# A change to a kernel

A Trainium2 kernel in Tile for eight cores. Each change is traced through the code before it is run; then its result is given, and at the end why.

## The inputs

From the reference program:

~~~python
D_MODEL = 1024
BATCH = 1
SEQ = 256
DEPTH = 2
MIX_WIDTH = D_MODEL
DN_HEAD_DIM = 128
DN_WIDTH = D_MODEL // 2
DN_HEADS = DN_WIDTH // DN_HEAD_DIM
SB_HEAD_DIM = 64
SB_WIDTH = MIX_WIDTH - DN_WIDTH
SB_HEADS = SB_WIDTH // SB_HEAD_DIM
CONV_K = 4
CHUNK = 64
SB_BLOCK = 128
D_FF = 2816
N_EXPERTS = 8
TOP_K = 2
D_FF_EXPERT = 3584
N_DENSE = (DEPTH + 1) // 2
N_MOE = DEPTH // 2
EPS = 1e-6
IN_SPLITS = (DN_WIDTH, DN_WIDTH, DN_WIDTH, DN_WIDTH, DN_HEADS, DN_HEADS, SB_WIDTH, SB_WIDTH, SB_WIDTH)
P_IN = sum(IN_SPLITS)
kernel_name = "hybrid_deltanet_stickbreaking_moe"
_drawn_inputs = setup_float32
def setup_float32(seed: int = 0) -> dict:
    key = jax.random.key(0)
    ks = jax.random.split(key, 19)
    def normal(k, shape, scale):
        return jax.random.normal(k, shape, jnp.float32) * scale
    def gain(k, shape):
        return 1.0 + 0.05 * jax.random.normal(k, shape, jnp.float32)
    x = normal(ks[0], (BATCH, SEQ, D_MODEL), 1.0)
    norm_mix_pre = gain(ks[1], (DEPTH, D_MODEL))
    norm_mix_post = gain(ks[2], (DEPTH, D_MODEL))
    norm_ffn_pre = gain(ks[3], (DEPTH, D_MODEL))
    norm_ffn_post = gain(ks[4], (DEPTH, D_MODEL))
    w_in = normal(ks[5], (DEPTH, D_MODEL, P_IN), D_MODEL ** -0.5)
    conv_w = normal(ks[6], (DEPTH, CONV_K, 3 * DN_WIDTH), CONV_K ** -0.5)
    dn_a_log = jnp.log(jax.random.uniform(ks[7], (DEPTH, DN_HEADS), jnp.float32, 1.0, 16.0))
    dt = jnp.exp(jax.random.uniform(ks[8], (DEPTH, DN_HEADS), jnp.float32, math.log(1e-3), math.log(1e-1)))
    dn_dt_bias = dt + jnp.log(-jnp.expm1(-dt))
    dn_norm_w = gain(ks[9], (DEPTH, DN_HEAD_DIM))
    sb_norm_w = gain(ks[10], (DEPTH, SB_HEAD_DIM))
    w_out = normal(ks[11], (DEPTH, MIX_WIDTH, D_MODEL), MIX_WIDTH ** -0.5)
    ffn_w_gate = normal(ks[12], (N_DENSE, D_MODEL, D_FF), D_MODEL ** -0.5)
    ffn_w_up = normal(ks[13], (N_DENSE, D_MODEL, D_FF), D_MODEL ** -0.5)
    ffn_w_down = normal(ks[14], (N_DENSE, D_FF, D_MODEL), D_FF ** -0.5)
    router_w = normal(ks[15], (N_MOE, D_MODEL, N_EXPERTS), D_MODEL ** -0.5)
    moe_w_gate = normal(ks[16], (N_MOE, N_EXPERTS, D_MODEL, D_FF_EXPERT), D_MODEL ** -0.5)
    moe_w_up = normal(ks[17], (N_MOE, N_EXPERTS, D_MODEL, D_FF_EXPERT), D_MODEL ** -0.5)
    moe_w_down = normal(ks[18], (N_MOE, N_EXPERTS, D_FF_EXPERT, D_MODEL), D_FF_EXPERT ** -0.5)
    return {"x": x, "norm_mix_pre": norm_mix_pre, "norm_mix_post": norm_mix_post,
            "norm_ffn_pre": norm_ffn_pre, "norm_ffn_post": norm_ffn_post, "w_in": w_in,
            "conv_w": conv_w, "dn_a_log": dn_a_log, "dn_dt_bias": dn_dt_bias, "dn_norm_w": dn_norm_w,
            "sb_norm_w": sb_norm_w, "w_out": w_out, "ffn_w_gate": ffn_w_gate, "ffn_w_up": ffn_w_up,
            "ffn_w_down": ffn_w_down, "router_w": router_w, "moe_w_gate": moe_w_gate,
            "moe_w_up": moe_w_up, "moe_w_down": moe_w_down}
def setup_float32(seed=0):
    import zlib
    import numpy as np
    out = dict(_drawn_inputs(seed))
    spreads = {}
    factors = {}
    for name, (base, spread) in spreads.items():
        noise = np.random.default_rng([zlib.crc32(name.encode()), seed]).standard_normal(out[name].shape)
        drawn = base * np.exp(spread * noise) if base else spread * noise
        out[name] = __import__('jax').numpy.asarray(drawn.astype(out[name].dtype))
    for name, factor in factors.items():
        out[name] = (out[name] * factor).astype(out[name].dtype)
    return out
def setup_inputs():
    return {k: jnp.asarray(v).astype(jnp.bfloat16) for k, v in setup_float32(0).items()}
~~~

## The kernel

This version passes the check below. Parts that the changes do not touch are left out, as marked.

~~~python
import math
from concourse import mybir
import concourse.bass as bass
from concourse.kernels.custom_comms.mesh import tile_mesh_einops_device
A = mybir.AluOpType
F = mybir.ActivationFunctionType
BF = mybir.dt.bfloat16
HF = mybir.dt.float16
FP = mybir.dt.float32
I32 = mybir.dt.int32
SYNC = mybir.DependencyInfo(mybir.DependencyClass.Sync, mybir.DependencyReason.DATA)
MESH = ("core_a", "core_b", "hbm")
GROUPS = [list(range(8))]
# ... lines 14 to 17 left out
FF = 3584
HSCALE = 1.0 / 16.0
def input_shard_spec():
    return {
# ... lines 22 to 25 left out
        "moe_w_up": (None, MESH, None, None),
        "moe_w_down": (None, MESH, None, None),
    }
class Kernel:
    def __init__(self, tc, ins, outs):
        self.tc, self.nc, self.ins, self.out = tc, tc.nc, ins, outs[0]
        self.uid = 0
    def nm(self, base):
        self.uid += 1
        return f"{base}_{self.uid}"
    TAGS = {
        "xn": "A4", "part": "A4", "hc": "A4", "xs": "B4", "rr": "B4", "junkx": "D4", "junky": "send", "xo": "recv",
        "lq": "gM", "rq": "ek", "rbt": "zr", "rb": "za", "yw": "eB", "xw": "Di", "ez": "ekn", "xw2": "zr", "yw2": "za",
        "yr": "kn", "nt": "sp_",
    }
    def sb(self, tag, shape, dt, pool=None):
        return (pool or self.mix).tile(shape, dt, name=self.nm(tag), tag=self.TAGS.get(tag, tag) if pool is None else tag)
    def ps(self, shape=(128, 512), dt=FP):
        return self.psum.tile(list(shape), dt, name=self.nm("ps"), tag="ps")
    def mm(self, out, lhsT, rhs, start, stop):
        return self.nc.tensor.matmul(out, lhsT, rhs, start=start, stop=stop)
    def warm(self, n, rhs):
        k, cols = rhs.partition_size(), rhs.free_size()
        for _ in range(n):
            self.mm(self.scr[:, 0:cols], self.ident16[0:k], rhs, True, True)
    def act(self, out, in_, func, **kw):
        return self.nc.scalar.activation(out=out, in_=in_, func=func, **kw)
    def tt(self, out, a, b, op, eng=None):
        return (eng or self.nc.vector).tensor_tensor(out=out, in0=a, in1=b, op=op)
    def ts(self, out, a, s1, s2, op0, op1=None, eng=None):
        kw = dict(out=out, in0=a, scalar1=s1, scalar2=s2, op0=op0)
        if op1 is not None:
            kw["op1"] = op1
        return (eng or self.nc.vector).tensor_scalar(**kw)
    def stt(self, out, a, s, b, op0, op1):
        return self.nc.vector.scalar_tensor_tensor(out=out, in0=a, scalar=s, in1=b, op0=op0, op1=op1)
    def cp(self, out, in_, eng=None):
        return (eng or self.nc.vector).tensor_copy(out=out, in_=in_)
    def a2a(self, out, in_):
        tile_mesh_einops_device(self.tc, out, in_, rearrange="R p S f -> S p R f", replica_groups=GROUPS)
    def ag(self, out, in_):
# ... lines 67 to 86 stand in the diff
        self.pref.append((lambda: ap, self.ins["moe_w_down"][0, 0][k * 128:(k + 1) * 128, :]))
    def slots(self, tags, ups, downs):
        half = FF // 2
        ts = [self.big.tile([128, half * ups + 1024 * downs], BF, name=self.nm("slot"), tag=t) for t in tags]
        for t in ts:
            for i in range(ups):
                self.put_up(t[:, half * i:half * i + half])
        for t in ts:
            for i in range(downs):
                self.put_down(t[:, half * ups + 1024 * i:half * ups + 1024 * i + 1024])
    def queue_late(self, pool):
        downs, self.pref = self.pref, []
        for i in range(len(self.late_up)):
            self.put_up(pool.tile([128, FF // 2], BF, name=f"mul{i}")[:])
        self.pref += downs
# ... lines 102 to 104 left out
        wd = self.ins["moe_w_down"][0, 0]
        for c in range(0, 8, 2):
            t = pool.tile([128, n, 256], BF, name=f"mdl{c}")
            self.mdl.append(t)
            self.pref.append((lambda t=t: t[:], wd[(28 - n) * 128:, 128 * c:128 * c + 256].rearrange("(f p) n -> p f n", p=128)))
    def prefetch(self, n, anchor=None):
        for _ in range(min(n, len(self.pref))):
            dst, src = self.pref.pop(0)
            i = self.nc.sync.dma_start(out=dst(), in_=src)
            if anchor is not None:
                self.tc.add_manual_dep(i.ins, anchor.ins.name, SYNC, reason="prefetch pacing")
    def load_win(self, l, extra=lambda: None, late=0):
        nc, big = self.nc, self.big
        w = self.big.tile([128, 8, 578], BF, name=f"win{l}", tag="win")
        src = self.ins["w_in"][l].rearrange("(k p) n -> p k n", p=128)
        p = self.pid_s
        ba = self.sb("ba8", [128, 8, 8], BF, self.const)
# ... lines 122 to 124 left out
        def column(col, off, n):
            return nc.sync.dma_start(out=w[:, :, col:col + n], in_=src[:, :, bass.ds(off, n)])
        for v in loads[:len(loads) - late]:
            if callable(v):
                v()
            elif v is None:
                nc.sync.dma_start(out=ba[:], in_=src[:, :, 2048:2056])
            else:
                column(*v)
        def rest(anchor):
            for v in loads[len(loads) - late:]:
                self.tc.add_manual_dep(column(*v).ins, anchor.ins.name, SYNC, reason="prefetch pacing")
        self.win_rest = rest
        hg = self.pid_g // 2
        nc.gpsimd.tensor_copy(out=w[:, :, 576:577], in_=ba[:, :, bass.ds(hg, 1)])
        nc.gpsimd.tensor_copy(out=w[:, :, 577:578], in_=ba[:, :, bass.ds(hg + 4, 1)])
        return w
    def load_wout(self, l, anchor=None, between=lambda: None):
        w = self.big.tile([128, 8, 1024], BF, name=f"wout{l}", tag="wout")
        src = self.ins["w_out"][l]
        for o in (0, 64):
            if o:
                between()
            d = self.nc.sync.dma_start(out=w[o:o + 64], in_=src[8 * o:8 * o + 512, :].rearrange("(r p) n -> p r n", p=64))
            if anchor is not None:
                self.tc.add_manual_dep(d.ins, anchor.ins.name, SYNC, reason="prefetch pacing")
        return w
    def constants(self):
        nc, c = self.nc, self.const
        g = nc.gpsimd
        def t(name, n, dt):
            keep = name in ("ones", "eps", "identf", "ident", "ident16", "cf", "lnq")
            return (c if keep else self.mix).tile([128, n], dt, name=name, tag=name)
        self.ones = t("ones", 128, BF)
        nc.vector.memset(self.ones[:], 1.0)
        self.eps = t("eps", 1, FP)
        nc.vector.memset(self.eps[:], EPS)
        onef = t("onef", 128, FP)
        nc.vector.memset(onef[:], 1.0)
        zerof = t("zerof", 128, FP)
        nc.vector.memset(zerof[:], 0.0)
        def sel(out, in_, cmp, fill, step=1, base=0, cm=-1, pat=None):
# ... lines 167 to 169 left out
        sel(self.identf[:], onef[:], A.is_equal, 0.0)
        self.ident = t("ident", 128, BF)
        g.tensor_copy(out=self.ident[:], in_=self.identf[:])
        self.ident16 = t("ident16", 128, HF)
        g.tensor_copy(out=self.ident16[:], in_=self.identf[:])
# ... lines 175 to 179 left out
        sel(self.tri[:], self.blk[:], A.is_ge, 0.0)
        negb = t("negb", 128, FP)
        self.ts(negb[:], self.blk[:], 1.0, 1e30, A.subtract, A.mult)
        self.mI = t("mI", 128, BF)
        sel(self.mI[:], negb[:], A.is_ge, -1e30)
        self.sneg = t("sneg", 128, BF)
        sel(self.sneg[:], zerof[:], A.is_gt, NEG)
# ... lines 187 to 189 left out
        sel(self.nrevtri[:], self.nones[:], A.is_ge, 0.0, step=-1, cm=1)
        b16 = t("b16t", 128, FP)
        sel(b16[:], onef[:], A.is_ge, 0.0, cm=1, pat=[[-16, 8], [0, 16]])
        sel(b16[:], b16[:], A.is_ge, 0.0, base=15, cm=-1, pat=[[16, 8], [0, 16]])
# ... lines 194 to 209 left out
    def params(self, prn):
        nc, ins = self.nc, self.ins
        self.prm = self.const.tile([128, 96], FP, name="prmT", tag="prmT")
        pt = self.ps((128, 1024), BF)
        nc.tensor.transpose(pt[:, 0:16], prn[:], self.ident[0:16, 0:16])
        self.cp(self.prm[:, 0:16], pt[:, 0:16])
    def params2(self):
        nc, ins = self.nc, self.ins
# ... lines 218 to 224 left out
    def params3(self, prm):
        nc = self.nc
        pt = self.ps((128, 1024), BF)
# ... lines 228 to 237 left out
    def params4(self):
        nc, ins = self.nc, self.ins
        prn, s, p = self.prn2, nc.sync, self.pid_s
        s.dma_start(out=prn[48:50, 0:64], in_=ins["dn_norm_w"][:, bass.ds((p % 2) * 64, 64)])
        s.dma_start(out=prn[48:50, 64:128], in_=ins["sb_norm_w"][:, :])
        s.dma_start(out=prn[50:52, 64:128], in_=ins["dn_norm_w"][:, bass.ds((p % 2) * 64, 64)])
    def params5(self):
        prn, nc = self.prn2, self.nc
        pt = self.ps((128, 1024), BF)
        nc.tensor.transpose(pt[:, 0:64], prn[:], self.ident[0:64, 0:64])
        self.cp(self.prm[:, 16:64], pt[:, 0:48])
        self.cp(self.prm[:, 88:92], pt[:, 48:52])
    def make_diag(self, l, eng, anchor=None):
# ... lines 251 to 254 left out
        for (t, n, o), e in zip(((dk, 128, 72), (dq, 128, 64), (dv, 64, 80)), eng):
            for j in range(4):
                i = self.ts(t[:, j, :], self.ident[0:n, 0:n], self.prm[0:n, o + r + j:o + r + j + 1], None, A.mult, eng=e)
                if anchor is not None:
                    self.tc.add_manual_dep(i.ins, anchor.ins.name, SYNC, reason="after the exchange")
# ... lines 260 to 265 left out
    def colnorm(self, y):
# ... lines 267 to 269 left out
        for c in range(8):
            self.mm(p[:, 0:32], self.ones[:], sq[:, c, :], c == 0, c == 7)
        if self.scr is not None:
            self.warm(5, sq[:].rearrange("p c t -> p (c t)"))
# ... lines 274 to 276 left out
    def wvec(self, row):
        return self.prm[:, row:row + 8].unsqueeze(2).to_broadcast([128, 8, 32])
    def residual(self, y, l, row):
# ... lines 280 to 282 left out
        self.tt(yw[:], yw[:], r[:].unsqueeze(1).to_broadcast([128, 8, 32]), A.mult)
        self.tt(self.x[:], self.x[:], yw[:], A.add)
    def prenorm(self, l, row, pool=None):
# ... lines 286 to 288 left out
        h = self.sb("hs", [128, 8, 32], HF, pool)
        self.tt(h[:], xw[:], r[:].unsqueeze(1).to_broadcast([128, 8, 32]), A.mult)
        return h
    def residual_prenorm(self, *a):
        with self.tc.manual_schedule(engines={mybir.EngineType.DVE}):
            return self.residual_prenorm_body(*a)
    def residual_prenorm_body(self, y, l, row, l2, row2, pool=None):
        b3 = [128, 8, 32]
        b4 = [128, 4, 32]
        x, G = self.x, self.nc.gpsimd
# ... lines 299 to 301 left out
        self.ts(xa[:], pA[:, 0:32], 1.0 / D / D, EPS / D, A.mult, A.add)
# ... lines 303 to 307 left out
        self.tt(xw2[:], x[:], self.wvec(row2 + 8 * l2), A.mult, eng=G)
# ... lines 309 to 316 left out
        for t, src in ((p, sy), (pC, sw), (pB, xy)):
            self.colsum(t[:, 0:32], src)
        self.warm_src = sw[:].rearrange("p c t -> p (c t)")
        self.warm(3, self.warm_src)
# ... lines 321 to 325 left out
        self.tt(yw2[:], yw[:], self.wvec(row2 + 8 * l2), A.mult, eng=G)
        qb = q[:].unsqueeze(1).to_broadcast(b3)
        self.tt(xw2[:], xw2[:], qb, A.mult, eng=G)
        base = self.sb("nb", [128, 32], FP)
        low = self.sb("nlow", [128, 32], FP)
        self.stt(base[:], p[:, 0:32], D * EPS, xa[:], A.add, A.mult)
        self.ts(low[:], p[:, 0:32], EPS / D, EPS * EPS, A.mult, A.add)
        t = self.sb("nt", [128, 32], FP)
        self.stt(t[:], pB[:, 0:32], 1.0 / D, q[:], A.mult, A.mult)
        self.stt(base[:], pC[:, 0:32], 1.0 / D, base[:], A.mult, A.add)
        self.tt(t[:], t[:], base[:], A.add)
# ... lines 337 to 339 left out
        self.act(l2t[:], t[:], F.Ln)
        self.act(r2[:], l2t[:], F.Exp, scale=-0.5)
        r = self.sb("nr", [128, 32], FP)
        self.act(r[:], lt[:], F.Exp, scale=-0.5)
        self.tt(yw2[:], xw2[:], yw2[:], A.add)
        h = self.sb("hs", b3, HF, pool)
# ... lines 346 to 355 stand in the diff
    def relayout(self, hr, pool=None):
        hc = self.sb("hc", [128, 8, 8, 32], HF, pool)
        v = hr[:].rearrange("p r c t -> p c r t")
        self.cp(hc[:, 0:5], v[:, 0:5])
        self.act(hc[:, 5:8], v[:, 5:8], F.Copy)
        return hc[:].rearrange("p c r t -> p c (r t)")
    def mixer(self, *a):
        E = mybir.EngineType
        with self.tc.manual_schedule(engines={E.PE, E.DVE}):
            return self.mixer_body(*a)
    def mixer_body(self, l, w, hmov, hstat, loads):
        nc, mm = self.nc, self.mm
        V, S, G = nc.vector, nc.scalar, nc.gpsimd
        dq, dk, dv = self.diag[l]
        def bc2(m):
            return m[:].unsqueeze(1).to_broadcast([128, 2, 128])
# ... lines 372 to 379 left out
        send = self.sb("send", [128, 8, 2, 32], FP)
        G.memset(send[64:128, :, 1, :], 0.0)
        cq = self.sb("cq", [128, 2, 260], HF)
        G.memset(cq[:, :, 0:4], 0.0)
        cv = self.sb("cv", [64, 260], HF)
        G.memset(cv[:, 0:4], 0.0)
        def sig(n, tag, shape):
            e = self.sb(tag, shape, FP)
            def step(i, src=None):
                if i == 0:
                    self.act(e[:], src, F.Exp, scale=-1.0)
# ... lines 391 to 395 left out
        def copy(out, in_, scale=1.0):
            self.act(out, in_, F.Copy, scale=scale)
        evs = [copy, self.cp]
        ident16, ident = self.ident16, self.ident
# ... lines 400 to 408 left out
        def part_proj(out, off, cs):
            for c in cs:
# ... lines 411 to 431 left out
        self.ts(y[:, 0:2], ba[:, 65, :], dt, None, A.add)
        self.ts(y[:, 2:4], ba[:, 64, :], -1.0, None, A.mult)
# ... lines 434 to 450 left out
        self.stt(sp[:], y[:], 0.0, ya[:], A.max, A.add)
        gg = self.sb("gg", [128, 4], FP)
        self.ts(gg[:, 0:2], sp[:, 0:2], self.negA[:, l:l + 1], None, A.mult)
        gM = self.sb("gM", [128, 2, 128], FP)
        self.ts(gM[:], sp[:, 0:2].unsqueeze(2).to_broadcast([128, 2, 128]), self.negA[:, l:l + 1], None, A.mult)
        self.ts(gg[:, 2:4], sp[:, 2:4], -1.0, None, A.mult)
# ... lines 457 to 556 left out
        ev, vstep = sig(3, "ev", [128, 128])
# ... lines 558 to 562 left out
        R = self.sb("R", [128, 2, 192], HF)
# ... lines 564 to 595 left out
        X, evac = level(4, 128, lv4, lambda: part_proj(psb[:, 0:256], 384, range(2, 3)))
# ... lines 597 to 679 left out
        def stat(b):
            pos = self.ps()
# ... lines 682 to 684 left out
        S16s, S32s, pos = [], [], [None, None]
# ... lines 686 to 745 left out
        pos[0] = self.ps()
# ... lines 747 to 749 left out
        square(0, pos[0])
        self.act(rb[64:128], t[64:128], F.Exp, scale=-0.5)
        pos[1] = self.ps()
        out(2)
        out(3)
        square(1, pos[1])
        stat(0)
        stat(1)
        gated(0, pos[0])
        self.stt(send[64:128, :, 0, :], tok(pb[64:128, 0:256]), self.prm[64:128, 88 + l:89 + l], tok(rb[64:128]), A.mult, A.mult)
        gated(1, pos[1])
        self.ssq_x()
        self.scr = self.scrpool.tile([128, 512], FP, name=self.nm("scr"), tag="scr")
        self.warm(8, osq[:])
        return send
    def outproj(self, l, send, w, n, more=lambda anchor: None):
        recv = self.sb("recv", [128, 8, 2, 32], FP)
        self.a2a(recv[:].rearrange("p r a t -> p r (a t)"), send[:].rearrange("p s a t -> p s (a t)"))
        more(self.anchor)
        self.prefetch(n, self.anchor)
        ss = self.sb("oss", [64, 4, 32], FP)
        r5 = recv[0:64].rearrange("p (j e) a t -> p j e a t", e=2)
        self.tt(ss[:], r5[:, :, 0, 1, :], r5[:, :, 1, 1, :], A.add)
        pm = self.sb("pm", [128, 8, 32], HF)
        self.act(pm[64:128], recv[64:128, :, 0, :], F.Copy)
        rs = self.sb("ors", [64, 4, 32], FP)
        lt = self.sb("olt", [64, 128], FP)
        self.act(lt[:], ss[:].rearrange("p j t -> p (j t)"), F.Ln, bias=self.eps[0:64, 0:1], scale=1.0 / 128)
        self.act(rs[:].rearrange("p j t -> p (j t)"), lt[:], F.Exp, scale=-0.5)
        p5 = pm[0:64].rearrange("p (j e) t -> p j e t", e=2)
        for e in range(2):
            self.tt(p5[:, :, e, :], r5[:, :, e, 0, :], rs[:], A.mult)
        py = [self.ps() for _ in range(2)]
        for c in range(8):
            for r in (0, 2, 4, 6, 1, 3, 5, 7):
                self.mm(py[c // 4][:, 32 * (c % 4):32 * (c % 4) + 32], w[:, r, 128 * c:128 * c + 128], pm[:, r, :], r == 0, r == 7)
        return self.halves(py)
    def ffn(self, wg, wu, wd, hmov):
# ... lines 788 to 801 left out
        for c in range(8):
# ... lines 803 to 807 left out
            if c % 2:
                self.anchor = self.act(part[:, :, c, :], i_, F.Copy)
            else:
                self.cp(part[:, :, c, :], i_)
        return part
    def reduce_scatter(self, part, rr, scale, pool=None):
        self.a2a(rr, part)
        if self.scr is not None:
            self.warm(15, part[:, 7, :])
        p = [self.ps() for _ in range(2)]
        ident = self.ident16 if scale == 1.0 else self.id16s
        v = rr if len(rr.shape) == 3 else None
# ... lines 820 to 834 left out
    def colsum(self, p, src):
        for c in range(8):
            self.mm(p, self.ones[:], src[:, c, :], c == 0, c == 7)
# ... lines 838 to 842 left out
    def moe(self, *a):
        E = mybir.EngineType
        with self.tc.manual_schedule(engines={E.PE, E.DVE}):
            return self.moe_body(*a)
    def moe_body(self, h, pool, psum):
        nc, tc, mm = self.nc, self.tc, self.mm
        V, S, G = nc.vector, nc.scalar, nc.gpsimd
# ... lines 850 to 933 stand in the diff
        self.tt(gate[:], gate[:], sel[:], A.mult, eng=G)
# ... lines 935 to 945 stand in the diff
        def ring(f):
            return gu[f % 3] if f >= 24 else (gu + [yp[1]])[f % 4]
        for f in range(28):
            t = ring(f)
            h, o = f // 14, (f % 14) * 128
            for i, ws in ((0, self.mg), (1, self.mu)):
                for k in range(8):
                    mm(dyn(t[:, i, :]), ws[k][h][:, o:o + 128], dyn(xg[:, k, :]), k == 0, k == 7)
            sg = pool.tile([128, 256], BF, name=f"msg{f}", tag=f"msg{f % 3}")
# ... lines 955 to 965 stand in the diff
        def down(c, f):
            i = f - len(self.md)
            w = self.md[f][:, 128 * c:128 * c + 128] if i < 0 else self.mdl[c // 2][:, i, 128 * (c % 2):128 * (c % 2) + 128]
# ... lines 969 to 975 stand in the diff
        ev = [lambda o, i: self.act(o, i, F.Copy), self.cp]
        def D(cs, e):
            for f in range(28):
# ... lines 979 to 985 stand in the diff
            pb = half(t, BF)
            m = len(cs)
            for i, c in enumerate(cs):
                for q in range(2):
                    nc.tensor.transpose(pb[:, 128 * (m * q + i):128 * (m * q + i) + 128], yT[:, c, 128 * q:128 * q + 128], self.ident[:])
# ... lines 991 to 998 stand in the diff
        D((2, 3), 1)
        TR((0, 1), gu[0], 1)
        D((4, 5), 0)
        TR((2, 3), gu[2], 0)
        SC((0, 1), misc[:], 1)
        D((6,), 1)
        TR((4, 5), gu[0], 0)
        SC((2, 3), half(yp[0], FP), 1)
        D((7,), 0)
        TR((6,), gu[2], 1)
        SC((4, 5), misc[:], 0)
        TR((7,), yp[2], 1)
        SC((6,), half(yp[0], FP), 0)
        SC((7,), half(yp[3], FP), 1)
        self.scr = yp[1][:].rearrange("p a n -> p (a n)")
        return t4[:, 2048:4096].bitcast(HF).rearrange("p (s f) -> p s f", s=8), t4[:, 4096:6144].bitcast(HF).rearrange("p (r f) -> p r f", r=8), fin
    def run(self):
        tc, nc, ins = self.tc, self.nc, self.ins
        self.pid_s = nc.sync.partition_id()
        self.pid_g = nc.gpsimd.partition_id()
        self.late_up = list(range(8))
        with tc.manual_schedule(engines={mybir.EngineType.Activation}), tc.tile_pool(name="const", bufs=1) as self.const:
            mw_cm = tc.tile_pool(name="mw", bufs=1, side="right")
            mw = mw_cm.__enter__()
            def wt(n, k, h):
                if n == "mu" and h == 1 and k in self.late_up:
                    return None
                return mw.tile([128, FF // 2], BF, name=f"{n}{k}_{h}")
            self.mg = [[wt("mg", k, h) for h in range(2)] for k in range(8)]
            self.mu = [[wt("mu", k, h) for h in range(2)] for k in range(8)]
            big_cm = tc.tile_pool(name="big", bufs=1)
            self.big = big_cm.__enter__()
            with (
                tc.tile_pool(name="mix", bufs=1) as self.mix,
                tc.tile_pool(name="scr", bufs=1, space=bass.MemoryType.PSUM) as self.scrpool,
# ... lines 1034 to 1041 stand in the diff
            ):
                self.mw_close = lambda: mw_cm.__exit__(None, None, None)
                fin_cm = tc.tile_pool(name="fin", bufs=1, side="right", reuse_waits="tile")
                self.open_fin = fin_cm.__enter__
                part, rr, fin = self.moe(h, pool, ps2)
# ... lines 1047 to 1052 stand in the diff
        for b, q in ((0, nc.sync), (1, nc.scalar)):
            q.dma_start(out=xn[:, b, :], in_=ins["x"][0, 128 * b:128 * b + 128, :])
        nc.scalar.preload_act_table_set("natural_log_exp_and_others")
        prn = self.const.tile([16, 128], BF, name="prn", tag="prn")
        nc.gpsimd.dma_start(out=prn[:], in_=ins["norm_mix_pre"].rearrange("l (c p) -> (l c) p", p=128))
        ad = self.const.tile([128, 2, 8], BF, name="ad", tag="ad")
        q = nc.gpsimd
        q.dma_start(out=ad[:, 0, :], in_=ins["dn_a_log"].rearrange("l h -> (l h)").partition_broadcast(128))
        q.dma_start(out=ad[:, 1, :], in_=ins["dn_dt_bias"].rearrange("l h -> (l h)").partition_broadcast(128))
        self.ad8 = ad
        prm = self.prm0 = self.const.tile([32, 128], BF, name="prm", tag="prm")
# ... lines 1064 to 1066 left out
        self.scr = self.scrpool.tile([128, 512], FP, name=self.nm("scr"), tag="scr")
        for _ in range(56):
            self.mm(self.scr[:, 0:128], self.ones[:], self.ones[:], True, True)
# ... lines 1070 to 1074 left out
        nc.vector.tensor_tensor_reduce(out=junk2[:, 512:1024], in0=xn[:, 1, 512:1024], in1=xn[:, 1, 512:1024], scale=1.0, scalar=0.0,
                                       op0=A.mult, op1=A.add, accum_out=ssx[:, 2:3])
        self.act(junk2[:, 0:512], xn[:, 1, 0:512], F.Square, accum_out=ssx[:, 1:2])
        self.tt(ssx[:, 1:2], ssx[:, 1:2], ssx[:, 2:3], A.add)
        r0 = self.sb("r0", [128, 2], FP)
        self.rsqrt(r0[:], ssx[:, 0:2], scale=1.0 / D)
# ... lines 1081 to 1087 stand in the diff
                for b in range(2):
                    cc = 2 * q + c
                    nc.tensor.transpose(pt[:, 256 * c + 128 * b:256 * c + 128 * b + 128], xs[:, b, 128 * cc:128 * cc + 128], self.ident16[:])
            for i in range(2):
                cc = 2 * q + i
                if q == 0 or (q == 2 and i == 0):
                    self.act(hT[:, cc, :], pt[:, 256 * i:256 * i + 256], F.Copy, scale=self.prm[:, cc:cc + 1])
                else:
                    self.ts(hT[:, cc, :], pt[:, 256 * i:256 * i + 256], self.prm[:, cc:cc + 1], None, A.mult)
        prn2 = self.prn2 = self.const.tile([64, 128], BF, name="prn2", tag="prn2")
        nc.gpsimd.memset(prn2[:], 0.0)
        for i, k in enumerate(("norm_mix_post", "norm_ffn_pre", "norm_ffn_post")):
            nc.gpsimd.dma_start(out=prn2[16 * i:16 * i + 16, :], in_=ins[k].rearrange("l (c p) -> (l c) p", p=128))
# ... lines 1101 to 1103 left out
        def small():
            self.params4()
            nc.sync.dma_start(out=xo[:], in_=ins["x"][0, bass.ds(self.pid_s * 32, 32), :])
        w_out = self.load_wout(0, between=small)
# ... lines 1108 to 1110 left out
        nc.sync.dma_start(out=wg[:], in_=ins["ffn_w_gate"][0].rearrange("(k p) n -> p k n", p=128))
        nc.sync.dma_start(out=wu[:], in_=ins["ffn_w_up"][0].rearrange("(k p) n -> p k n", p=128))
        nc.sync.dma_start(out=wd[:, 0:2, :], in_=ins["ffn_w_down"][0, 0:256, :].rearrange("(k p) n -> p k n", p=128))
        nc.sync.dma_start(out=wd[0:96, 2, :], in_=ins["ffn_w_down"][0, 256:352, :])
        self.queue_moe()
        def hook():
            self.params5()
            px = self.ps((128, 1024), BF)
            for c in range(8):
                nc.tensor.transpose(px[:, 32 * c:32 * c + 32], xo[:, 128 * c:128 * c + 128], self.ident[0:32, 0:32])
            self.x = self.sb("xT", [128, 8, 32], FP, self.const)
# ... lines 1122 to 1163 stand in the diff
        E = mybir.EngineType
        with self.tc.manual_schedule(engines={E.PE, E.DVE}):
            self.tail_body(*a)
    def tail_body(self, part, rr, pool, ps2):
        nc = self.nc
        sb0 = self.sb
        self.sb = lambda tag, shape, dt, p=None: sb0(tag, shape, dt, p or pool)
        banks = iter(("gu0", "gu1", "gu2", "yp0"))
        self.ps = lambda shape=(128, 512), dt=FP: ps2.tile(list(shape), dt, name=self.nm("psf"), tag=next(banks))
# ... lines 1173 to 1177 left out
        pt = self.ps((64, 512), HF)
        for g in range(2):
            for c in range(8):
                self.mm(p[32 * g:32 * g + 32, 0:1], sq[:, c, :], self.ones[:, 0:1], c == 0, c == 7)
        for c in range(8):
            nc.tensor.transpose(pt[32 * (c // 4):32 * (c // 4) + 32, 128 * (c % 4):128 * (c % 4) + 128], yw[:, c, :], self.ident16[:])
# ... lines 1184 to 1186 left out
        self.stt(xn[:], pt[:], r[:, 0:1], self.xnat[:], A.mult, A.add)
        xa = pool.tile([128, 4096], BF, name="xall", tag="xall")[0:64].rearrange("p (r d) -> p r d", r=8)
        self.ag(xa, xn[:])
# ... lines 1190 to 1192 left out
def kernel(tc, ins, outs):
    Kernel(tc, ins, outs).run()
~~~

## The check

Each version is built for the chip and then run in the instruction-level simulator with its race detector on. The run must end, and the outputs must be finite and agree with the reference within bounds. A version can fail by a data race, a semaphore race, a deadlock, NaN or inf, wrong values, a read of memory that it has not written, or a refusal by the build. The simulator fills memory that was never written with NaN and refuses most reads of bytes that still belong to an earlier tile. Tile gives a tile its slot at its first write; tiles of one tag take their slots in the order in which the code first writes them, while other ready work may be reordered; a deadlock over slots is found when the kernel is built.

## Change 1, to the kernel above

~~~diff
--- before.py
+++ after.py
@@ -67,20 +67,23 @@
         tile_mesh_einops_device(self.tc, out, in_, repeat="R p f -> S p R f", replica_groups=GROUPS)
     def queue_moe(self):
         wg, wu, wd = (self.ins[k][0, 0] for k in ("moe_w_gate", "moe_w_up", "moe_w_down"))
-        q = []
+        self.pref = []
         half = FF // 2
         for h in range(2):
             for k in range(8):
                 for dst, src in ((self.mg, wg), (self.mu, wu)):
                     t = dst[k][h]
                     if t is not None:
-                        q.append((lambda t=t: t[:], src[k * 128:(k + 1) * 128, h * half:(h + 1) * half]))
-        self.pref = q
+                        self.queue_up(t[:], src[k * 128:(k + 1) * 128, h * half:(h + 1) * half])
         self.md, self.mdl = [], []
     def put_up(self, ap):
         k = self.late_up.pop(0)
         self.mu[k][1] = ap
-        self.pref.append((lambda: ap, self.ins["moe_w_up"][0, 0][k * 128:(k + 1) * 128, FF // 2:]))
+        self.queue_up(ap, self.ins["moe_w_up"][0, 0][k * 128:(k + 1) * 128, FF // 2:])
+    def queue_up(self, dst, src):
+        n = FF // 4
+        for i in range(2):
+            self.pref.append((lambda i=i: dst[:, n * i:n * i + n], src[:, n * i:n * i + n]))
     def put_down(self, ap):
         k = len(self.md)
         self.md.append(ap)
@@ -346,10 +349,14 @@
         self.anchor = self.tt(h[:], yw2[:], r2[:].unsqueeze(1).to_broadcast(b3), A.mult)
         yr = self.sb("yr", b3, FP)
         self.tt(yr[:], yw[:], r[:].unsqueeze(1).to_broadcast(b3), A.mult)
-        self.anchor2 = self.tt(x[:], x[:], yr[:], A.add)
+        self.add_x = lambda: self.tt(x[:], x[:], yr[:], A.add)
+        if pool is None:
+            self.anchor2 = self.add_x()
         return h
+    def hrbuf(self):
+        return self.const.tile([128, 1184], FP, name=self.nm("hr"), tag="hr")
     def gather_h(self, h):
-        hr = self.sb("hr", [128, 8, 8, 32], HF, self.const)
+        hr = self.hrbuf()[:, 0:1024].bitcast(HF).rearrange("p (r c t) -> p r c t", r=8, c=8)
         self.warm(21, self.warm_src)
         self.ag(hr[:].rearrange("p r c t -> p r (c t)"), h[:].rearrange("p c t -> p (c t)"))
         return (lambda c: hr[:, :, c, :]), hr
@@ -850,84 +857,75 @@
         def sb(tag, shape, dt):
             return self.sb(tag, shape, dt, pool)
         self.queue_late(pool)
-        t14 = pool.tile([128, 7168], BF, name="t14a", tag="t14")
         hr = self.hr2
         gu = [psum.tile([128, 2, 256], FP, name=f"gu{i}") for i in range(3)]
         yp = [psum.tile([128, 2, 256], FP, name=f"yp{i}") for i in range(4)]
         misc = psum.tile([128, 512], FP, name="misc")
-        for t in gu:
+        for t in gu + yp[1:]:
             for i in range(2):
                 mm(t[:, i, :], self.ident16[:], self.warm_src, True, True)
+        xg = sb("xg", [128, 8, 256], BF)
+        V.memset(xg[:], 0.0)
         xnat = self.xnat = sb("xn32", [64, 512], FP)
         pb = gu[2][0:64].rearrange("p a n -> p (a n)")
         for c in range(8):
             nc.tensor.transpose(pb[32 * (c // 4):32 * (c // 4) + 32, 128 * (c % 4):128 * (c % 4) + 128], self.x[:, c, :], self.identf[:])
         self.scr = yp[3][:].rearrange("p a n -> p (a n)")
-        self.warm(5, h[:].rearrange("p c t -> p (c t)"))
-        lg = misc[:, 0:18].rearrange("p (b e) -> p b e", b=2)
-        hc = t14[:, 2048:4096].bitcast(HF).rearrange("p (c r t) -> p c r t", c=8, r=8)
-        v = hr.rearrange("p r c t -> p c r t")
         self.prefetch(100, self.anchor2)
-        self.cp(hc[:, 0:5], v[:, 0:5])
-        self.act(hc[:, 5:8], v[:, 5:8], F.Copy)
-        hc = t14[:, 2048:4096].bitcast(HF).rearrange("p (c t) -> p c t", c=8)
-        def hs(c, b):
-            return hc[:, c, 128 * b:128 * b + 128]
-        self.warm(2, h[:].rearrange("p c t -> p (c t)"))
-        for b in range(2):
-            for c in range(8):
-                mm(lg[:, b, :], hs(c, b), self.rw[:, c, :], c == 0, c == 7)
         self.cp(xnat[:], pb)
-        ls = sb("ls", [128, 2, 9], FP)
-        self.cp(ls[:], lg)
-        m8 = sb("m8", [128, 2, 8], FP)
-        for b in range(2):
-            V.max(out=m8[:, b, :], in_=ls[:, b, 0:8])
-        own = ls[:, :, 8]
-        selh = sb("selh", [128, 2], BF)
-        self.tt(selh[:], own, m8[:, :, 1], A.is_ge)
+        own, m8 = hr[:, 0:2, 128:136], hr[:, 0:2, 136:144]
+        hn = hr.rearrange("p k d -> p (k d)").bitcast(BF).rearrange("p (k d) -> p k d", k=8)
+        selh = hn[:, 0:2, 288:296]
+        self.warm(3, h[:].rearrange("p c t -> p (c t)"))
+        mm(misc[:, 0:8], self.stri[:], selh[:, 0, :], True, True)
+        mm(misc[:, 8:16], self.stri[:], selh[:, 1, :], True, False)
+        mm(misc[:, 8:16], self.ones[:], selh[:, 0, :], False, True)
+        mm(misc[:, 16:24], self.ones[:], selh[:, 0, :], True, False)
+        mm(misc[:, 16:24], self.ones[:], selh[:, 1, :], False, True)
+        self.warm(4, h[:].rearrange("p c t -> p (c t)"))
+        sel = sb("sel", [128, 2], FP)
+        self.cp(sel[:].unsqueeze(2), selh[:, :, bass.ds(self.pid_g, 1)], G)
+        d = sb("rd", [128, 2, 2], FP)
+        self.tt(d[:, 0, :].unsqueeze(2), own[:, :, bass.ds(self.pid_g, 1)], m8[:, :, 0:1], A.subtract, eng=G)
+        self.tt(d[:, 1, :].unsqueeze(2), m8[:, :, 1:2], m8[:, :, 0:1], A.subtract, eng=G)
+        pos = sb("pos", [128, 3], FP)
+        pe = sb("pe", [128, 3, 8], FP)
+        self.tt(pe[:], misc[:, 0:24].rearrange("p (b e) -> p b e", b=3), self.mine[:].unsqueeze(1).to_broadcast([128, 3, 8]), A.mult)
+        V.tensor_reduce(out=pos[:], in_=pe[:], axis=mybir.AxisListType.X, op=A.add)
         def half(t, dt):
             return t[:].rearrange("p a n -> p (a n)").bitcast(dt)
-        ptr = [half(yp[i], HF) for i in range(3)]
-        hn = t14[:, 4096:6144].bitcast(HF).rearrange("p (b d) -> p b d", b=2)
-        for c in range(8):
-            nc.tensor.transpose(ptr[0][:, 128 * c:128 * c + 128], hs(c, 0), self.ident16[:])
-        self.warm(3, h[:].rearrange("p c t -> p (c t)"))
-        mm(misc[:, 32:33], self.stri[:], selh[:, 0:1], True, True)
-        mm(misc[:, 33:34], self.stri[:], selh[:, 1:2], True, False)
-        mm(misc[:, 33:34], self.ones[:], selh[:, 0:1], False, True)
-        mm(misc[:, 34:35], self.ones[:], selh[:, 0:1], True, False)
-        mm(misc[:, 34:35], self.ones[:], selh[:, 1:2], False, True)
-        for c in range(8):
-            nc.tensor.transpose(ptr[1 + c // 4][:, 128 * (c % 4):128 * (c % 4) + 128], hs(c, 1), self.ident16[:])
-        self.warm(3, h[:].rearrange("p c t -> p (c t)"))
-        d = sb("rd", [128, 2, 2], FP)
-        sel = sb("sel", [128, 2], FP)
-        self.tt(sel[:], own, m8[:, :, 1], A.is_ge)
-        self.tt(d[:, 0, :], own, m8[:, :, 0], A.subtract)
-        self.tt(d[:, 1, :], m8[:, :, 1], m8[:, :, 0], A.subtract)
-        self.act(hn[:, 0, :], ptr[0], F.Copy)
-        self.act(hn[:, 1, 0:512], ptr[1][:, 0:512], F.Copy)
-        pos = sb("pos", [128, 3], FP)
-        self.cp(pos[:], misc[:, 32:35])
-        Pm = sb("Pm", [128, 2, 256], HF)
+        cnt = [sb(f"cnt{i}", [1, 1], I32) for i in range(2)]
+        self.ts(cnt[0][:], pos[0:1, 2:3], 1.0, 256.0, A.max, A.min, eng=G)
+        c2 = sb("cntf", [1, 1], FP)
+        self.ts(c2[:], pos[0:1, 2:3], 128.0, 256.0, A.subtract, A.mult, eng=G)
+        self.ts(cnt[1][:], c2[:], 1.0, 256.0, A.max, A.min, eng=G)
+        Pm = sb("Pm", [128, 2, 256], BF)
         for b in range(2):
             self.ts(Pm[:, b, :], self.iota[:], pos[:, b:b + 1], sel[:, b:b + 1], A.is_equal, A.mult)
-        self.cp(hn[:, 1, 512:1024], ptr[2][:, 0:512])
         ed = sb("red", [128, 2, 2], FP)
         self.act(ed[:], d[:], F.Exp)
         S.preload_act_table_set("silu_and_others")
-        cnt = sb("cnt", [1, 1], I32)
-        self.ts(cnt[:], pos[0:1, 2:3], 1.0, 256.0, A.max, A.min)
-        xg = sb("xg", [128, 8, 256], BF)
+        def shape(eng, i, k, more=()):
+            reg = eng.shape_register(i)
+            n = eng.value_load(cnt[k][0:1, 0:1], min_val=1, max_val=256)
+            eng.move_shape([reg], [[(1, n), *more]])
+            return lambda ap: ap.shape_from_register(reg)
+        dyn = shape(nc.tensor, 0, 0)
+        pairs = [shape(e, 0, 0, ((256, 2),)) for e in (S, V)]
+        def evac_slots(e, o, i):
+            o, i = pairs[e](o), pairs[e](i)
+            if e:
+                V.tensor_copy(out=o, in_=i)
+            else:
+                S.activation(out=o, in_=i, func=F.Copy)
         gate = sb("gate", [128, 2], FP)
         out = [yp[i] for i in (3, 2, 0, 1)]
         for b in range(2):
             for c in range(8):
-                mm(out[c // 2][:, c % 2, :], hn[:, b, 128 * c:128 * c + 128], Pm[:, b, :], b == 0 and c % 2 == 0, b == 1 and c % 2 == 1)
+                mm(dyn(out[c // 2][:, c % 2, :]), hn[:, 2 * (c // 2) + b, 128 * (c % 2):128 * (c % 2) + 128], dyn(Pm[:, b, :]), b == 0 and c % 2 == 0, b == 1 and c % 2 == 1)
                 if b == 1 and c % 2 == 1:
                     i = c // 2
-                    (self.cp, lambda o, i: self.act(o, i, F.Copy))[i % 2](xg[:, 2 * i:2 * i + 2, :], out[i][:])
+                    evac_slots(1 - i % 2, xg[:, 2 * i:2 * i + 2, :], out[i][:])
         self.ts(ed[:, 1, :], ed[:, 1, :], 1.0, None, A.add, eng=G)
         V.reciprocal(out=ed[:, 1, :], in_=ed[:, 1, :])
         self.tt(gate[:], ed[:, 0, :], ed[:, 1, :], A.mult, eng=G)
@@ -935,11 +933,6 @@
         Pg = sb("Pg", [128, 2, 256], BF)
         for b in range(2):
             self.ts(Pg[:, b, :], self.iota[:], pos[:, b:b + 1], gate[:, b:b + 1], A.is_equal, A.mult, eng=G)
-        reg = nc.tensor.shape_register(0)
-        n = nc.tensor.value_load(cnt[0:1, 0:1], min_val=1, max_val=256)
-        nc.tensor.move_shape([reg], [[(1, n)]])
-        def dyn(ap):
-            return ap.shape_from_register(reg)
         t14 = pool.tile([128, 7168], BF, name="t14b", tag="t14")
         hid = t14[:].rearrange("p (f n) -> p f n", f=28)
         PT = sb("PT", [128, 2, 256], BF)
@@ -955,11 +948,14 @@
             self.act(sg[:], t[:, 0, :], F.Silu)
             self.tt(hid[:, f, :], t[:, 1, :], sg[:], A.mult)
             if f == 7:
+                dyn2 = shape(nc.tensor, 1, 1)
                 mb = misc[:].bitcast(BF)
                 for q in range(2):
                     for b in range(2):
                         nc.tensor.transpose(mb[:, 256 * q + 128 * b:256 * q + 128 * b + 128], Pg[:, b, 128 * q:128 * q + 128], self.ident[:])
-                self.cp(PT[:], mb[:, 0:512].rearrange("p (q n) -> p q n", q=2))
+                for q in range(2):
+                    self.cp(PT[:, q, :].rearrange("p (s b u) -> p b s u", b=2, u=16),
+                            mb[:, 256 * q:256 * q + 256].rearrange("p (b s u) -> p b s u", b=2, u=16))
         S.preload_act_table_set("natural_log_exp_and_others")
         bank = [yp[i] for i in (0, 2, 3, 1)]
         acc = [bank[c // 2][:, c % 2, :] for c in range(7)] + [gu[1][:, 0, :]]
@@ -969,7 +965,7 @@
             mm(dyn(acc[c]), w, dyn(hid[:, f, :]), f == 0 and (c % 2 == 0 or c == 7), f == 27 and (c % 2 == 1 or c == 6))
         self.mw_close()
         fin = self.open_fin()
-        yT = self.sb("xg", [128, 8, 256], BF, pool)
+        yT = xg
         t4 = self.sb("mtail", [128, 6144], BF, fin)
         yn = t4[:, 0:2048].rearrange("p (q d) -> p q d", q=2)
         part = t4[:, 2048:4096].bitcast(HF).rearrange("p (s c t) -> p s c t", s=8, c=8)
@@ -979,7 +975,7 @@
                 for c in cs:
                     down(c, f)
             if len(cs) == 2:
-                ev[e](yT[:, cs[0]:cs[0] + 2, :], bank[cs[0] // 2][:])
+                evac_slots(e, yT[:, cs[0]:cs[0] + 2, :], bank[cs[0] // 2][:])
             else:
                 ev[e](yT[:, cs[0], :], acc[cs[0]])
         def TR(cs, t, e):
@@ -991,8 +987,9 @@
             ev[e](yn[:, :, 128 * cs[0]:128 * cs[0] + 128 * m], pb[:, 0:256 * m].rearrange("p (q d) -> p q d", q=2))
         def SC(cs, o, e):
             for i, c in enumerate(cs):
-                for q in range(2):
-                    mm(o[:, 256 * i:256 * i + 256], yn[:, q, 128 * c:128 * c + 128], PT[:, q, :], q == 0, q == 1)
+                u = o[:, 256 * i:256 * i + 256]
+                mm(u, yn[:, 0, 128 * c:128 * c + 128], PT[:, 0, :], True, False)
+                mm(dyn2(u), yn[:, 1, 128 * c:128 * c + 128], dyn2(PT[:, 1, :]), False, True)
             m = len(cs)
             ev[e](part[:, :, cs[0]:cs[0] + m, :], o[:, 0:256 * m].rearrange("p (c s t) -> p s c t", c=m, s=8))
         D((0, 1), 0)
@@ -1034,8 +1031,9 @@
                 tc.tile_pool(name="ps", bufs=7, space=bass.MemoryType.PSUM) as self.psum,
             ):
                 h = self.front()
-                self.hr2 = self.sb("hr", [128, 8, 8, 32], HF, self.const)
-                self.ag(self.hr2[:].rearrange("p r c t -> p r (c t)"), h[:].rearrange("p c t -> p (c t)"))
+                self.hr2 = self.hrbuf()[:].rearrange("p (k d) -> p k d", k=8)
+                ht = self.route(h)
+                tile_mesh_einops_device(self.tc, self.hr2, ht[:], repeat="R (k u) d -> S (R u) k d", sizes={"u": 16}, replica_groups=GROUPS)
             with (
                 tc.tile_pool(name="moe", bufs=1, reuse_waits="tile") as pool,
                 tc.tile_pool(name="ps2", bufs=1, space=bass.MemoryType.PSUM, reuse_waits="tile") as ps2,
@@ -1047,6 +1045,23 @@
                 self.tail(part, rr, fin, ps2)
                 fin_cm.__exit__(None, None, None)
             big_cm.__exit__(None, None, None)
+    def route(self, h):
+        V, nc = self.nc.vector, self.nc
+        ht = self.ht
+        p = self.ps()
+        pt = self.ps((128, 1024), HF)
+        for c in range(8):
+            self.mm(p[0:32, 0:8], h[:, c, :], self.rw[:, c, 0:8], c == 0, c == 7)
+        for c in range(8):
+            nc.tensor.transpose(pt[32 * (c // 2):32 * (c // 2) + 32, 128 * (c % 2):128 * (c % 2) + 128], h[:, c, :], self.ident16[:])
+        m8 = ht[0:32, 136:144]
+        with self.tc.manual_schedule(engines={mybir.EngineType.DVE}):
+            V.max(out=m8, in_=p[0:32, 0:8])
+            self.ts(ht[0:32, 144:148].bitcast(BF), p[0:32, 0:8], m8[:, 1:2], None, A.is_ge)
+            self.cp(ht[0:32, 128:136], p[0:32, 0:8])
+            self.add_x()
+        self.anchor2 = self.act(ht[:, 0:128].bitcast(BF), pt[:, 0:256], F.Copy)
+        return ht
     def front(self):
         tc, nc, ins = self.tc, self.nc, self.ins
         xn = self.sb("xn", [128, 2, 1024], BF)
@@ -1081,7 +1096,7 @@
         xs = self.sb("xs", [128, 2, 1024], HF)
         for b in range(2):
             self.ts(xs[:, b, :], xn[:, b, :], r0[:, b:b + 1], None, A.mult)
-        hT = self.sb("hr", [128, 8, 256], HF, self.const)
+        hT = self.hrbuf()[:, 0:1024].bitcast(HF).rearrange("p (c t) -> p c t", c=8)
         for q in range(4):
             pt = self.ps((128, 1024), HF)
             for c in range(2):
@@ -1122,42 +1137,46 @@
             self.cp(self.x[:], px[:, 0:256].rearrange("p (c t) -> p c t", c=8))
         self.hook = hook
         send = self.mixer(0, w_in, lambda c: hT[:, c, :], lambda c, b: hT[:, c, 128 * b:128 * b + 128], None)
-        rwt = self.const.tile([128, 8, 9], BF, name="rw", tag="rw")
+        rwt = self.const.tile([128, 8, 8], BF, name="rw", tag="rw")
         rsrc = ins["router_w"][0].rearrange("(k p) e -> p k e", p=128)
-        nc.sync.dma_start(out=rwt[:, :, 0:8], in_=rsrc)
-        nc.gpsimd.tensor_copy(out=rwt[:, :, 8:9], in_=rwt[:, :, bass.ds(self.pid_g, 1)])
+        nc.sync.dma_start(out=rwt[:], in_=rsrc)
         self.rw = rwt
         w_in = self.load_win(1, late=4)
-        y = self.outproj(0, send, w_out, 3, self.win_rest)
+        y = self.outproj(0, send, w_out, 6, self.win_rest)
         h = self.residual_prenorm(y, 0, 16, 0, 32)
         self.diag.append(self.make_diag(1, [nc.gpsimd] * 3, self.anchor2))
         hmov, _ = self.gather_h(h)
         w_out = self.load_wout(1, self.anchor2)
-        self.prefetch(3, self.anchor2)
+        self.prefetch(6, self.anchor2)
         part = self.ffn(wg, wu, wd, hmov)
         self.slots(("fwg", "fwu"), 1, 1)
         self.slots(("fwd",), 0, 3)
         rr = self.sb("rr", [128, 8, 256], HF)
         self.ssq_x()
         y = self.reduce_scatter(part[:].rearrange("p s c t -> p s (c t)"), rr[:], 1.0 / HSCALE)
-        self.prefetch(3, self.anchor)
+        self.prefetch(7, self.anchor)
         h = self.residual_prenorm(y, 0, 48, 1, 0)
         hmov, hr = self.gather_h(h)
-        self.prefetch(14, self.anchor2)
+        self.prefetch(29, self.anchor2)
         hc = self.relayout(hr)
         hstat = lambda c, b: hc[:, c, 128 * b:128 * b + 128]
         send = self.mixer(1, w_in, hmov, hstat, None)
         self.slots(("win",), 2, 1)
-        y = self.outproj(1, send, w_out, 4)
+        y = self.outproj(1, send, w_out, 7)
         self.slots(("wout",), 0, 8)
-        self.prefetch(3, self.anchor)
+        self.prefetch(5, self.anchor)
         h = self.residual_prenorm(y, 1, 16, 1, 32, self.const)
         onef = self.const.tile([128, 128], FP, name="onef2", tag="onef2")
         nc.vector.memset(onef[:], 1.0)
         self.stri = self.const.tile([128, 128], BF, name="stri", tag="stri")
         nc.gpsimd.affine_select(out=self.stri[:], in_=onef[:], pattern=[[1, 128]], compare_op=A.is_gt, fill=0.0, base=0,
                                 channel_multiplier=-1)
-        self.iota = self.const.tile([128, 256], FP, name="iota", tag="iota")
+        self.iota = self.const.tile([128, 256], BF, name="iota", tag="iota")
+        self.ht = self.const.tile([128, 148], FP, name="ht", tag="ht")
+        nc.gpsimd.memset(self.ht[:, 128:148], 0.0)
+        self.mine = self.const.tile([128, 8], FP, name="mine", tag="mine")
+        nc.gpsimd.memset(self.mine[:], 0.0)
+        nc.gpsimd.tensor_copy(out=self.mine[:, bass.ds(self.pid_g, 1)], in_=onef[:, 0:1])
         nc.gpsimd.iota(self.iota[:], pattern=[[1, 256]], base=0, channel_multiplier=0, allow_small_or_imprecise_dtypes=True)
         return h
     def tail(self, *a):
~~~

### Trace

1. Hunks in order.
- `queue_moe`, `put_up`, `queue_up`: each gate/up prefetch becomes two entries of 896 columns.
- `residual_prenorm_body`: the `x` update becomes `add_x`, immediate only when `pool is None`.
- `hrbuf`: tag `hr` in `const`, [128,1184] fp32, viewed as HF by `gather_h` and `hT`.
- `moe_body`: routing is read from the gathered buffer; new `xg` memset, `pe`, `cnt0`, `cnt1`, bf16 `Pm`, shape registers on ACT and DVE and a second one on PE; `sel` is now filled on GpSimd; `yT = xg`; `PT` columns permuted; `SC` second half via `dyn2`.
- `run`, `route`: new gather of `ht` [128,148].
- `front`: `rw` shrinks to 8 columns, `iota` becomes bf16, `ht` and `mine` are new, prefetch counts change.

2. Prefetch counts. Main entries: 8 `mg` plus 8 `mu` tiles for h=0 and 8 `mg` for h=1, so 24 tiles and 48 entries. Calls take 6+6+7+29 = 48. Next in the queue are U1a U1b U2a U2b D0..D4, then from `win` U3a U3b U4a U4b D5. `outproj(1, ..., 7)` takes U1, U2, D0..D2; `prefetch(5)` takes D3, D4, U3a, U3b, U4a. Could U3a wait on something later? Its slot is tag `win`, whose last reader is `mixer(1, w_in, ...)`, earlier in the code. U4b is left in `downs` and goes out with `prefetch(100, ...)`; a tile written by several DMAs is merely tracked. In `queue_up`, `i=i` is bound and `dst`, `src` are per call; 896·2 = 1792 covers the half.

3. Does the deferred `add_x` run before `x` is read? Only the last `residual_prenorm` passes `self.const`; `route` calls `self.add_x()` while `mix` is open, so `yr` still exists. The transposes of `self.x` in `moe_body` follow in program order. `anchor2` is then the ACT copy in `route`, set before `prefetch(100, self.anchor2)`.

4. `hrbuf` views: 1024 fp32 columns bitcast give 2048 HF = 8·8·32. `hr2` is 8·148 = 1184, exact. `hr[:]` in `gather_h` and `relayout` now slices a view, which is still a 4-D access pattern.

5. `route`. Logits go to `p[0:32, 0:8]` over c=0..7 with start at 0. Transposes write `pt` partitions 32·(c//2) and columns 128·(c%2): c=0 gives 0..31/0..127, c=3 gives 32..63/128..255, c=7 gives 96..127/128..255. All 128×256 are written before the ACT copy. Runs are even-length 2-byte runs on word boundaries, as the Trainium skill's PSUM page asks of a transpose. Who writes the rest of `ht`? `memset(self.ht[:, 128:148], 0.0)` covers partitions 32..127; `max`, `is_ge` and `cp` fill 0..31 at columns 136:144, 144:148 and 128:136. Nothing is unwritten. The mask in bf16 is 0 or 1, exact.

6. Gather mapping. Source partition k·16+u; with k = 2·(c//2)+b, token = 16b+u. Destination is partition 16R+u, slot k. `hn[:, 2 * (c // 2) + b, 128 * (c % 2):...]` therefore picks chunk c for half b. `selh` is bf16 288:296, i.e. fp32 144:148; `own` and `m8` match 128:136 and 136:144 at k=0,1. The source partition splits as (k u): a single SBUF DMA stepping partitions in a later dim would mis-address, by the Trainium skill's DMA page. How the helper divides this into DMAs is not printed, so no fault can be rested on it.

7. Positions. Token (R,b,u) sits at partition 16R+u, half b. `stri` counts within b; `ones` adds all of b=0 for b=1. Each start=True into `misc` clears the bank's bits but not its data, and each two-matmul group ends before the next starts, so 0:24 hold final sums. `pe` times `mine` keeps this core's column; `mine` is memset then set at `pid_g`. `iota` 0..255 is exact in bf16, and `pos` stays fp32.

8. Counts. `cnt[0]` lies in 1..256. For count 100, c2 = -7168, giving 1; for 128, 0 gives 1; for 129, 256 gives 256. Each engine loads its own register. The `pairs` shape (1,n),(256,2) matches the step of 256 in both `xg[:, 2i:2i+2, :]` and a bank's [2,256]. ACT and DVE read PSUM and write SBUF, which is legal.

9. PSUM in the gather matmul. For b=0, even c starts and clears the bank; odd c then overwrites its clear columns; b=1 adds. Only n columns per half are evacuated, so columns past n of `yp[0]`, which no warm-up wrote, are not read here. `xg` past n keeps the memset zeros.

10. Do full-width reads meet unwritten PSUM? The Silu and multiply read all 256 columns of ring tiles `gu[0..2]` and `yp[1]`. `for t in gu + yp[1:]` wrote both halves of each with a 256-column `warm_src`. Single chunks read `acc[6]` = `yp[1][:, 0, :]` and `acc[7]` = `gu[1][:, 0, :]` in full: also covered. Pairs use `evac_slots`, hence `yp[0]` past n is again unread. The stale values are finite.

11. `yT = xg`: chunks 0..5 past n are zero, and 6 and 7 are finite leftovers. `PT` rows for slots at or past the count are zero, since `pos` of a selected token is below the count; the products vanish. The write after the last up-projection read is a tracked WAR.

12. `PT` columns: destination (s b u) from source (b s u) gives 32s+16b+u, the global token, which the `s=8` split in `SC` expects. In `SC` the first matmul writes all 256 columns with start; `dyn2` adds either 256 columns or one. With count ≤ 128, `PT[:, 1, :]` is zero, so dropping it is harmless. Chunk i=1's start clears bits only after i=0's pair is finished. Here `yp[0]` is written in full before its full read.

13. Engine order as a cycle? DVE: memset `xg`, `xnat`, `pe`, `pos`, `Pm`, value load, evacuations. PE: warm, transposes, counts after the gather, value load, gather matmuls. GpSimd supplies `sel` from the gather and `cnt` from `pos`; both sources precede their consumers. `warm_src` is read in PE order ahead of the first `moe` pool write in the code. `exp` precedes the Silu preload. No wait points forward.

14. Space: `hr` +640 B, `ht` 592, `mine` 32, `iota` −512, `rw` −16; about 0.7 KiB, and the total cannot be formed from the printed lines.

15. Weighing: no fault was found. The riskiest access is the full-width read of partly written `acc[6]`/`acc[7]` and ring tiles, closed by `for t in gu + yp[1:]` and zero `PT` rows. The remaining doubt lies in the unseen gather helper and register-shaped ACT/DVE operands. The forecast is a pass.

Verdict before the run: it passes the check (chance of passing: 79 in 100).

### Result

The version passed the check.

## Why change 1 passed

A near version produced NaN or inf:

~~~text
concourse.bass_interp.WorkerFailure: Worker process crashed during simulation: 8 (exit code 1)
Worker 8 raised bass_rust.NonfiniteError: ht_1922 has 2 nan elements, 0.005278716216216216%
~~~

From that version to this one (the hunks that bear on the fault; 9 others are left out):

~~~diff
--- before.py
+++ after.py
@@ -347,10 +350,12 @@
         yr = self.sb("yr", b3, FP)
         self.tt(yr[:], yw[:], r[:].unsqueeze(1).to_broadcast(b3), A.mult)
-        self.anchor2 = self.tt(x[:], x[:], yr[:], A.add)
+        self.add_x = lambda: self.tt(x[:], x[:], yr[:], A.add)
+        if pool is None:
+            self.anchor2 = self.add_x()
         return h
     def hrbuf(self):
-        return self.const.tile([128, 2368], BF, name=self.nm("hr"), tag="hr")
+        return self.const.tile([128, 1184], FP, name=self.nm("hr"), tag="hr")
     def gather_h(self, h):
-        hr = self.hrbuf()[:, 0:2048].bitcast(HF).rearrange("p (r c t) -> p r c t", r=8, c=8)
+        hr = self.hrbuf()[:, 0:1024].bitcast(HF).rearrange("p (r c t) -> p r c t", r=8, c=8)
         self.warm(21, self.warm_src)
         self.ag(hr[:].rearrange("p r c t -> p r (c t)"), h[:].rearrange("p c t -> p (c t)"))
@@ -867,10 +872,8 @@
             nc.tensor.transpose(pb[32 * (c // 4):32 * (c // 4) + 32, 128 * (c % 4):128 * (c % 4) + 128], self.x[:, c, :], self.identf[:])
         self.scr = yp[3][:].rearrange("p a n -> p (a n)")
-        self.warm(5, h[:].rearrange("p c t -> p (c t)"))
         self.prefetch(100, self.anchor2)
         self.cp(xnat[:], pb)
-        hn = hr
-        own = hn[:, 0:2, 256:272].bitcast(FP)
-        m8 = hn[:, 0:2, 272:288].bitcast(FP)
+        own, m8 = hr[:, 0:2, 128:136], hr[:, 0:2, 136:144]
+        hn = hr.rearrange("p k d -> p (k d)").bitcast(BF).rearrange("p (k d) -> p k d", k=8)
         selh = hn[:, 0:2, 288:296]
         self.warm(3, h[:].rearrange("p c t -> p (c t)"))
@@ -1051,9 +1055,11 @@
         for c in range(8):
             nc.tensor.transpose(pt[32 * (c // 2):32 * (c // 2) + 32, 128 * (c % 2):128 * (c % 2) + 128], h[:, c, :], self.ident16[:])
-        m8 = ht[0:32, 272:288].bitcast(FP)
-        V.max(out=m8, in_=p[0:32, 0:8])
-        self.ts(ht[0:32, 288:296], p[0:32, 0:8], m8[:, 1:2], None, A.is_ge)
-        self.cp(ht[0:32, 256:272].bitcast(FP), p[0:32, 0:8])
-        self.anchor2 = self.act(ht[:, 0:256], pt[:, 0:256], F.Copy)
+        m8 = ht[0:32, 136:144]
+        with self.tc.manual_schedule(engines={mybir.EngineType.DVE}):
+            V.max(out=m8, in_=p[0:32, 0:8])
+            self.ts(ht[0:32, 144:148].bitcast(BF), p[0:32, 0:8], m8[:, 1:2], None, A.is_ge)
+            self.cp(ht[0:32, 128:136], p[0:32, 0:8])
+            self.add_x()
+        self.anchor2 = self.act(ht[:, 0:128].bitcast(BF), pt[:, 0:256], F.Copy)
         return ht
     def front(self):
@@ -1167,6 +1173,9 @@
                                 channel_multiplier=-1)
         self.iota = self.const.tile([128, 256], BF, name="iota", tag="iota")
-        self.ht = self.const.tile([128, 296], BF, name="ht", tag="ht")
-        nc.gpsimd.memset(self.ht[:, 256:296], 0.0)
+        self.ht = self.const.tile([128, 148], FP, name="ht", tag="ht")
+        nc.gpsimd.memset(self.ht[:, 128:148], 0.0)
+        self.mine = self.const.tile([128, 8], FP, name="mine", tag="mine")
+        nc.gpsimd.memset(self.mine[:], 0.0)
+        nc.gpsimd.tensor_copy(out=self.mine[:, bass.ds(self.pid_g, 1)], in_=onef[:, 0:1])
         nc.gpsimd.iota(self.iota[:], pattern=[[1, 256]], base=0, channel_multiplier=0, allow_small_or_imprecise_dtypes=True)
         return h
~~~

Change 1 puts fp32 logits, the sorted `m8` and bf16 data in one tile, `ht`, and it could most easily have broken on that tile's declared dtype. The line that keeps it right is `self.ht = self.const.tile([128, 148], FP, name="ht", tag="ht")`, with `hrbuf` declared FP to match.

The near version declared `[128, 296], BF` and wrote the floats through `ht[0:32, 272:288].bitcast(FP)` and `ht[0:32, 256:272].bitcast(FP)`. The message names `ht` and a share of 0.005278716216216216%: 2 of 37,888 elements, which is 128 × 296, so the check counted bf16 elements. The low half of a finite fp32 word is arbitrary mantissa bits, and read as bf16 it can have an all-ones exponent. Likely one logit caused both, since `V.max` over eight logits repeats each in `m8`.

The rule is that where finiteness is tested on an operand read, it is tested in the dtype of the view through which it is read; the gather reads `ht[:]` with no bitcast, so here that is the tile's declared dtype, as the message's count shows. Viewed as FP, a pair of bf16 values takes its exponent from the upper bf16, so finite pairs stay finite. The fp16 views of `hrbuf` are safe too: their data is written and read as fp16. The near version's readers used the FP view, so likely no value was wrong; chip effect not run.

The trace in hindsight. The forecast was right. Step 5 came nearest to the deciding place: it showed every byte of `ht` written and the mask exact, but did not ask how the mixed bytes read in the tile's own dtype. Step 15 therefore named the full-width PSUM reads as riskiest, while the near version broke on `ht`. The recounts hold: 6+6+7+29 = 48, and 640+592+32−512−16 = 736 bytes. Step 6 left the gather helper open because its code is not printed, and step 15 added the register-shaped ACT and DVE operands; the run settles both for the simulator only.

To carry over. When a change packs fp32 and 16-bit data into one tile through `bitcast`, check whether finite contents can look like NaN in the dtype of each view through which they are read, which is the declared dtype where the read takes no bitcast: fp32 words read as bf16 can, finite bf16 or fp16 pairs read as fp32 cannot.
